# A change to a kernel

A Trainium2 kernel in raw Bass. Each change is traced through the code before it is run; then its result is given, and at the end why.

## The inputs

From the reference program:

~~~python
D_MODEL = 1024
BATCH = 1
SEQ = 256
DEPTH = 1
N_META = 16
HEAD_DIM = 64
MIX_WIDTH = D_MODEL
W_A = MIX_WIDTH // 2
W_B = MIX_WIDTH - W_A
N_HEADS_A = W_A // HEAD_DIM
N_HEADS_B = W_B // HEAD_DIM
CONV_A_WIDTH = 3
CONV_B_WIDTH = 31
IN_PROJ_WIDTH = 3 * W_A + 2 * W_B
D_FF = ((8 * D_MODEL // 3 + 255) // 256) * 256
RMS_EPS = 1e-6
LN_EPS = 1e-5
DEPTH_2 = 2
BLOCK = 128
EPS = 1e-6
SB_HEADS = 8
SW_HEADS = 8
SW_KV_HEADS = 2
SW_GROUP = SW_HEADS // SW_KV_HEADS
WINDOW = 128
SB_WIDTH = SB_HEADS * HEAD_DIM
SW_Q_WIDTH = SW_HEADS * HEAD_DIM
SW_KV_WIDTH = SW_KV_HEADS * HEAD_DIM
EVEN_SPLITS = [SB_WIDTH, SB_WIDTH, SB_WIDTH, SW_Q_WIDTH, SW_KV_WIDTH, SW_KV_WIDTH]
EVEN_IN_WIDTH = sum(EVEN_SPLITS)
EVEN_OUT_WIDTH = SB_WIDTH + SW_Q_WIDTH
REL_BUCKETS = 32
REL_MAX_DIST = 128
MLA_HEADS = 16
MLA_NOPE_DIM = 64
MLA_ROPE_DIM = 32
MLA_V_DIM = 64
MLA_Q_RANK = 384
MLA_KV_RANK = 256
MLA_DOWN_WIDTH = MLA_Q_RANK + MLA_KV_RANK + MLA_ROPE_DIM
ROPE_THETA = 10000.0
def setup_inputs(seed=0):
    out = dict(first_inputs(seed))
    for name, value in second_inputs(seed + 1).items():
        if name != "x":
            out[name + "_2"] = value
    return out
def setup_inputs(seed=0):
    import zlib
    import numpy as np
    out = dict(_drawn_inputs(seed))
    spreads = {}
    factors = {'conv_b_bias': 2.803,
     'ln_b_bias': 5.278,
     'attn_norm_2': 6.967,
     'ffn_norm_2': 4.388,
     'even_sinks_2': 8.0,
     'mla_q_norm_2': 8.0,
     'mla_kv_norm_2': 8.0,
     'final_norm_2': 2.839}
    for name, (base, spread) in spreads.items():
        noise = np.random.default_rng([zlib.crc32(name.encode()), seed]).standard_normal(out[name].shape)
        drawn = base * np.exp(spread * noise) if base else spread * noise
        out[name] = __import__('jax').numpy.asarray(drawn.astype(out[name].dtype))
    for name, factor in factors.items():
        out[name] = (out[name] * factor).astype(out[name].dtype)
    return out
~~~

## The kernel

This version passes the check below. Parts that the changes do not touch are left out, as marked.

~~~python
from contextlib import ExitStack
import concourse.bass as bass
import concourse.mybir as mybir
import numpy as np
from concourse.alu_op_type import AluOpType as ALU
F32, F32R, I32 = mybir.dt.float32, mybir.dt.float32r, mybir.dt.int32
ACT = mybir.ActivationFunctionType
P = 128
D = 1024
KT = D // P
T = 256
NB = T // P
META = 16
TM = T + META
# ... lines 15 to 50 left out
C_ID, C_MSB, C_MLA, C_FR, C_SG, C_PAR, C_TRI, C_OH, C_NM = 0, 128, 384, 640, 641, 642, 644, 772, 1155
# ... lines 52 to 57 left out
N_EARLY = 8
# ... lines 59 to 68 left out
def constants():
    c = np.zeros((P, C_END), np.float32)
    i = np.arange(P)
    c[:, C_ID:C_ID + P] = i[:, None] == i[None, :]
# ... lines 73 to 91 left out
def build(nc, a, out):
    ctx = ExitStack()
    with ctx:
# ... lines 95 to 101 left out
        x0f = sb("x0", [P, 2 * KT * TM], F32R)
        x1f = sb("x1", [P, 2 * KT * T], F32R)
        xi = x0f[:, :].rearrange("p (k a t) -> p k a t", a=2, t=TM)
# ... lines 105 to 113 left out
        con = sb("con", [P, C_TRI])
# ... lines 115 to 117 left out
        oner = sb("oner", [P, P], F32R)
# ... lines 119 to 121 left out
        rB = sb("rB", [P, TM])
# ... lines 123 to 133 left out
        bank = [ctx.enter_context(nc.psum_tensor(f"bank{i}", [P, 512], F32)) for i in range(8)]
# ... lines 135 to 147 left out
        gstage = un[0:N_EARLY, 4480:4480 + P]
# ... lines 149 to 155 left out
        va_ = [un[:, TM * j:TM * (j + 1)] for j in range(8)]
        b1 = [un[:, 8 * TM + T * j:8 * TM + T * (j + 1)] for j in range(2)]
# ... lines 158 to 163 left out
        GP = PAD + TM
        gb = un[:, 3072:3072 + CT * GP].rearrange("p (c t) -> p c t", t=GP)
        U0 = 3072 + CT * GP
        ub = un[:, U0:U0 + CT * TM].rearrange("p (c t) -> p c t", t=TM)
        Z0 = U0 + CT * TM
# ... lines 169 to 179 left out
        ident = con[:, C_ID:C_ID + P]
        ones = oner[:, :].bitcast(F32)
# ... lines 182 to 188 left out
        id_landed, gain_landed = sem("id_landed"), sem("gain_landed")
        misc_landed, out_landed = sem("misc_landed"), sem("out_landed")
        S = {}
        def g(name):
            if name not in S:
                S[name] = sem(name)
            return S[name]
# ... lines 196 to 219 left out
        def _(sp):
# ... lines 221 to 228 left out
            for j in range(20):
                if j == R:
                    sp.dma_start(con[:, P:C_TRI], a["shapes"][:, P:C_TRI]).then_inc(con_landed, 16)
# ... lines 232 to 324 left out
                         w[:, 0:D].rearrange("p (k h c) -> p k h c", k=KT, h=4))]
            n = DK[j % 3] * P if name.startswith("down") else D
            return [(src[:, 0:n], w[:, 0:n])]
        def acc_tile(stage, j):
            if stage == "out":
                return bank[j // 2][:, T * (j % 2):T * (j % 2 + 1)]
            return bank[(TILE0[stage] + j) % 4][:, 0:T]
        def stick_banks(i):
            return ((bank[4], bank[5]), (bank[6], bank[0]), (bank[2], bank[3]))[i % 3]
        def score_banks(base, i):
            if base == 0:
                return (bank[2], bank[3]) if i % 2 else (bank[6], bank[0])
            return (bank[2], bank[3]) if i % 2 else (bank[4], bank[5])
        def turn_bank(base, n):
            return (bank[4], bank[5])[n % 2] if base == 0 else (bank[6], bank[0])[n % 2]
        def out_bank(b, half):
            return (bank[4], bank[5], bank[6], bank[(TILE0["down2"] + 4) % 4])[2 * half + b]
        def acc_bank(ph, m):
            return acc_tile(PHASE[ph], m)
        EARLY = {("mo", 0): 4, ("mo", 1): 5}
        def wide_bank(stage, j):
            return bank[EARLY.get((stage, j), (TILE0[stage] + j) % 4)]
        def halves(stage, j):
            return wide_bank(stage, j)[:, 0:T], wide_bank(stage, j)[:, T:2 * T]
        def qk_offset(n):
            return (QA + T * n, KA_ + T * (n - 4), QB + T * (n - 8))[n // 4]
        def value_views(dst, vi, b, slot, par, window):
            half = slice(HD * par, HD * (par + 1))
            if window:
                return dst[:, b, NH + par:NH + 4:2, half], vt[vi % 2][:, 0:2 * HD].rearrange("p (h c) -> p h c", c=HD)
            return (dst[:, b, slot + par:slot + 4:2, half],
                    vt[vi % 2].rearrange("p (h c) -> p h c", c=HD)[:, par:4:2, :])
        def latent_values(dst, s, b, par):
            half = slice(HD * par, HD * (par + 1))
            src = acc_tile("ukv", 4 * s + 2 + b).rearrange("p (h c) -> p h c", c=HD)[:, par:4:2, :]
            return dst[:, b, 4 * s + par:4 * s + 4:2, half], src
        def pair_ready(pair):
            n = 2 * pair + 2
            return (g("sb_pv_done"), n) if n <= NH else (g("sm_pv_done"), n - NH)
        def pair_dst(pair):
            if pair < NH:
                return x1h[:, pair, :], x1l[:, pair, :]
            return x0h[:, pair - NH, 0:T], x0l[:, pair - NH, 0:T]
        def latent(c):
            return ("mla_q_norm_2", c, "q", c) if c < 3 else ("mla_kv_norm_2", c - 3, "kv", c - 3)
        def rot_buf(r):
            return [un[:, 1536 + T * (2 * (r % 3) + j):1536 + T * (2 * (r % 3) + j + 1)] for j in range(2)]
        GLU_STEP = {3: 0, 5: 1, 8: 2, 11: 3}
        TAP_STEP = (6, 9, 12, 15)
        DIAG_STEP = {1: 0, 2: 0, 3: 0, 4: 1, 5: 1, 6: 1, 8: 2, 9: 2, 10: 2, 11: 3, 12: 3, 13: 3}
        DIAG_LO_STEP = {2: 0, 4: 1}
        LIM = 3.1415925
        C1 = 6.28125
        C2 = float(np.floor((2 * np.pi - C1) * 2.0 ** 22) / 2.0 ** 22)
        TWO_PI = (C1, C2, float(2 * np.pi - C1 - C2))
        @block.tensor
        def _(pe):
            def mm3(o, w, x, first, last):
                pe.matmul(o, w[0], x[0], start=first, stop=False, skip_group_check=True)
                pe.matmul(o, w[0], x[1], start=False, stop=False, skip_group_check=True)
                return pe.matmul(o, w[1], x[0], start=False, stop=last, skip_group_check=True)
            def mm3_pair(os, ws, xs, first, last):
                for w_, x_, start, stop in ((0, 0, first, False), (0, 1, False, False), (1, 0, False, last)):
                    out = [pe.matmul(o, w[w_], x[x_], start=start, stop=stop, skip_group_check=True)
                           for o, w, x in zip(os, ws, xs)]
                return out
            def mm2(o, w, x, first, last):
                if not first:
                    pe.matmul(o[:, 0:T], w[1], x[:, 0], start=False, stop=False, skip_group_check=True)
                ins = pe.matmul(o[:, 0:2 * T], w[0], x, start=first, stop=last, skip_group_check=True)
                if first:
# ... lines 396 to 404 stand in the diff
                return bank[t % 4][:, 0:n]
            def kt_outer(stage, x, ready, n=T, c0=0, bank_free=None, nt=2, after=None, upper=None):
                s, t = SLOT0[stage], TILE0[stage]
                if bank_free:
                    pe.wait_ge(bank_free[0], bank_free[1] - 4 + nt)
                pe.wait_ge(lo_done, s + nt)
                for k in range(KT):
                    if k == 0 and upper:
                        upper()
                        ws = [wt((s + j) % R, 0) for j in range(nt)]
                        os = [acc(t + j, 2 * T if stage in WIDE else n) for j in range(nt)]
                        for w_, o in zip(ws, os):
                            for part in range(2):
                                pe.matmul(o[:, 0:n], w_[part], x[:, 0, 0, c0:c0 + n], start=part == 0, stop=False,
                                          skip_group_check=True)
                        ready(0)
                        for w_, o in zip(ws, os):
                            pe.matmul(o[:, T:2 * T] if stage in WIDE else o, w_[0], x[:, 0, 1, c0:c0 + n], start=False,
                                      stop=False, skip_group_check=True)
                        continue
                    ready(k)
                    if after and k:
                        after(k - 1)
                    for j in range(nt):
                        if stage in WIDE:
                            ins = mm2(acc(t + j, 2 * T), wt((s + j) % R, k * P), x[:, k], k == 0, k == KT - 1)
                        else:
                            ins = mm3(acc(t + j, n), wt((s + j) % R, k * P),
                                      (x[:, k, 0, c0:c0 + n], x[:, k, 1, c0:c0 + n]), k == 0, k == KT - 1)
                        if k == KT - 1:
                            ins.then_inc(prod, 1)
                if after:
                    after(KT - 1)
            def square_sum(name):
                def add(k):
                    pe.wait_ge(g("sq_done"), SQ0[name] + k + 1)
                    for b in range(NB):
                        ins = pe.matmul(bank[6][:, b:b + 1], sq[:, k % 2, b * P:(b + 1) * P], onec[:, 0:1],
                                        start=k == 0 and b == 0, stop=k == KT - 1, skip_group_check=True)
                    ins.then_inc(g("stat_sum_done") if k == KT - 1 else g("sq_summed"), 1)
                return add
            def tile8(s, r, t, x, n=T, c0=0, wide=False, between=None):
                pe.wait_ge(lo_done, s + 1)
                for k in range(KT):
                    if between and k == 5:
                        between()
                    if wide:
                        ins = mm2(acc(t, 2 * T), wt(r, k * P), x[:, k], k == 0, k == KT - 1)
                    else:
                        ins = mm3(acc(t, n), wt(r, k * P), (x[:, k, 0, c0:c0 + n], x[:, k, 1, c0:c0 + n]),
                                  k == 0, k == KT - 1)
                ins.then_inc(prod, 1)
            def stat_sum(n):
                name, c = SUMS[n]
                direct = name in LAST_DIRECT
                pe.wait_ge(g("ssq_done"), SS0[name] + c - (3 if direct else 1))
                pe.wait_ge(g("rB_done"), n + 1)
                if n == 0:
                    pe.wait_ge(g("lnt_done"), CT)
                for b in range(NB):
                    ins = pe.matmul(bank[7][:, b:b + 1], ssq[:, b * P:(b + 1) * P], onec[:, 0:1],
                                    start=b == 0, stop=b == NB - 1 and not direct, skip_group_check=True)
                if direct:
                    for m in (c - 2, c - 1):
                        pe.wait_ge(g("sq_done"), SQ0[name] + m + 1)
                        for b in range(NB):
                            ins = pe.matmul(bank[7][:, b:b + 1], sq[:, m % 2, b * P:(b + 1) * P], onec[:, 0:1],
                                            start=False, stop=b == NB - 1 and m == c - 1, skip_group_check=True)
                ins.then_inc(g("stat_sum_done"), 1)
            def stat_rows(n):
                pe.wait_ge(g("rstd_done"), n + 3)
                for b in range(NB):
# ... lines 477 to 489 stand in the diff
            def late_constants():
                pe.wait_ge(cwb_landed, 16)
                pe.wait_ge(g("res_copied"), KT)
                pe.transpose(bank[5][:, 0:KB * CT], cstage[0:KB * CT, :], con[0:KB * CT, C_ID:C_ID + KB * CT]).then_inc(g("cwb_turned"), 1)
                pe.wait_ge(vec_landed, 16 * (len(VEC) - 1))
                n = N_VROWS - N_EARLY
                pe.transpose(bank[6][:, 0:n], vstage[0:n, :], con[0:n, C_ID:C_ID + n]).then_inc(g("vec_turned"), 1)
                pe.wait_ge(misc_landed, 16 * 4)
                pe.matmul(bank[4][0:NH, 0:JJ], tab[:, :], onehot, start=True, stop=True).then_inc(g("tab_turned"), 1)
            def in_free(j):
                if j < 8:
                    pe.wait_ge(g("glu_in"), j + 1)
                elif j < 16:
                    pe.wait_ge(g("ch_in"), j - 8 + 1)
                else:
                    pe.wait_ge(g("b_in"), j - 16 + 1)
            def taps(i):
                pe.wait_ge(g("glu_lo"), i + 1)
                pe.wait_ge(g("diag_hi"), TAPS_PE * (i + 1))
                if i < 2:
                    pe.wait_ge(g("diag_lo"), i + 1)
                else:
                    pe.wait_ge(g("diag_low"), TAPS_PE * (i - 1))
                o = bank[4 + i][:, 0:T]
                if i == 0:
                    pe.wait_ge(g("tab_copied"), 1)
                elif i == 1:
                    pe.wait_ge(g("cwb_copied"), 1)
                elif i == 2:
                    pe.wait_ge(g("vec_copied"), 1)
                if i == 3:
                    pe.wait_ge(g("rB_done"), 1)
                for q in range(TAPS_PE):
                    k = KB - TAPS_PE + q
                    d = (TAPS_PE * (i % 2) + q) * P
                    x = (g_hi[:, i % 2, k:k + T], g_lo[:, i % 2, k:k + T])
                    ins = mm3(o, (arh[:, d:d + P], arl[:, d:d + P]), x, q == 0, q == TAPS_PE - 1)
                ins.then_inc(g("taps_done"), 1)
            def ln_sums(p_):
                for b in range(NB):
                    for i in range(CT):
                        src = zb if p_ == 0 else zsq
                        ins = pe.matmul(bank[7][:, b:b + 1], src[:, i, b * P:(b + 1) * P], onec[:, 0:1],
                                        start=i == 0 and b == 0, stop=i == CT - 1, skip_group_check=True)
                ins.then_inc(g("ln_sum"), 1)
            def ln_rows(factors):
                for b in range(NB):
                    ins = pe.matmul(bank[7][:, b * P:(b + 1) * P], factors[b].broadcast_to([P, P]), ident, start=b == 0,
                                    stop=b == NB - 1, skip_group_check=True)
# ... lines 539 to 544 stand in the diff
                w_ = t1 - t0
                ins = pe.matmul(bank[7][:, t0:t1], rstd[0:w_, q:q + 1].broadcast_to([w_, P]), ident[0:w_, 0:w_],
# ... lines 547 to 557 stand in the diff
                    tile8(j, j % R, j, xi, TM, 0)
                if j in TAP_STEP:
                    taps(TAP_STEP.index(j))
                if j == 18:
                    pe.wait_ge(g("z_done"), CT)
                    ln_sums(0)
            def out_part(s):
                p_, late = s % 4, s // 4
                pe.wait_ge(lo_done, SLOT0["out"] + s + 1)
                if not late:
                    pe.wait_ge(g("b_in"), p_ + 1)
                for q in range(4):
                    k = 4 * late + q
                    pe.wait_ge(g("mixl_done"), k + 1)
                    for m in range(2):
                        ins = mm3(acc_tile("out", 2 * p_ + m), wt((SLOT0["out"] + s) % R, q * 2 * P + m * P),
                                  (x1h[:, k, :], x1l[:, k, :]), k == 0 and m == 0, k == KT - 1)
                ins.then_inc(prod, 1)
            out_part(0)
            pe.wait_ge(g("mean_done"), 1)
            ln_rows([st[:, 0, 3 + b:4 + b] for b in range(NB)])
            out_part(1)
            pe.wait_ge(g("zsq_done"), CT)
            pe.wait_ge(g("zc_done"), CT)
            ln_sums(1)
            out_part(2)
            pe.wait_ge(g("rstd_done"), 2)
            ln_rows([rstd[:, b:b + 1] for b in range(NB)])
            out_part(3)
            def evac_sem(ph):
                if PHASE[ph] in ("out", "down0"):
                    return g("sq_done"), SQ0["y0" if ph == 0 else "y1"]
                return g("res_done"), 8 * ph
            def early(stage, x, ready, k0, k1):
                s = SLOT0[stage]
                pe.wait_ge(lo_done, s + 2)
                for k in range(k0, k1):
                    ready(k)
                    for j in range(2):
                        ins = mm2(wide_bank(stage, j), wt((s + j) % R, k * P), x[:, k], k == 0, k == KT - 1)
                        if k == KT - 1:
                            ins.then_inc(prod, 1)
            def square_stage(ph, x, ready, bank_free, begun=0):
                stage = PHASE[ph]
                if begun:
                    early(stage, x, ready, begun, KT)
                else:
                    kt_outer(stage, x, ready, bank_free=bank_free)
                sm, c0 = evac_sem(ph)
                s0, t0 = SLOT0[stage], TILE0[stage]
                for j in range(2, 4):
                    pe.wait_ge(bank_free[0], bank_free[1] - 3 + j)
                    tile8(s0 + j, (s0 + j) % R, t0 + j, x, wide=True)
                for j in range(4, 8):
                    pe.wait_ge(sm, c0 + j - 3)
                    tile8(s0 + j, (s0 + j) % R, t0 + j, x, wide=True)
            def gu_body(f, i, x, j0=0, j1=4, between=None):
                s0, t0 = SLOT0[f"gu{f}"], TILE0[f"gu{f}"]
                for j in range(j0, j1):
                    if not (isinstance(i, int) and i == 0):
                        pe.wait_ge(g("halves_added"), 4 * i + (2 * FT * f + j - 3))
                    tile8(s0 + 4 * i + j, (s0 + j) % R, t0 + j, x, wide=f"gu{f}" in WIDE, between=between)
            def gate_up(f, x, ph, bank_free, n):
                if f == 0:
                    kt_outer("gu0", x, x_ready(ph), bank_free=bank_free, nt=3, after=square_sum("x0"), upper=x_upper(ph))
                else:
                    kt_outer(f"gu{f}", x, x_ready(ph), bank_free=bank_free, upper=x_upper(ph))
                    stat_sum(n)
                pe.wait_ge(bank_free[0], bank_free[1])
                if f == 0:
                    gu_body(f, 0, x, 3, between=lambda: stat_rows(n))
# ... lines 629 to 634 left out
            def down_stage(f):
# ... lines 636 to 638 left out
                def body(i, first):
                    for m in range(4):
                        if first:
# ... lines 642 to 644 left out
                        for c in range(3):
                            pe.wait_ge(lo_done, s0 + 12 * i + 3 * m + c + 1)
                            for k in range(DK[c]):
                                kk = DS[c] + k
                                if first and m == 0:
                                    pe.wait_ge(g("hl_done"), FT * f + kk + 1)
                                w_ = wt((s0 + 3 * m + c) % R, k * P)
                                if f"down{f}" in WIDE and not (f == 2 and not first and m == 3):
# ... lines 653 to 664 left out
            pe.wait_ge(g("mats_done"), 4)
            spin(11, bank[5][:, 0:T])
            stat_sum(0)
            spin(9, bank[5][:, 0:T])
            stat_rows(0)
            spin(14, bank[5][:, 0:T])
            gate_up(0, x0, 0, (g("sq_done"), SQ0["y0"] + 8), 1)
            down_stage(0)
            spin(7, bank[5][:, 0:T])
            stat_sum(2)
            spin(9, bank[5][:, 0:T])
            stat_rows(2)
            spin(14, bank[5][:, 0:T])
# ... lines 678 to 680 left out
            for j in range(3, 8):
# ... lines 682 to 685 left out
                tile8(s0 + j, (s0 + j) % R, t0 + j, X, between=(lambda: stat_rows(3)) if j == 3 else None)
            def values(j, stage_slot, t, x, kts, cols, first, last):
                s = stage_slot
                pe.wait_ge(lo_done, s + 1)
                for b in range(NB):
                    for q, k in enumerate(kts):
                        ins = mm3(bank[(t + b) % 4][:, 0:cols],
                                  (x[:, k, 0, b * P:(b + 1) * P], x[:, k, 1, b * P:(b + 1) * P]),
                                  wt(s % R, q * cols, cols), first and q == 0, last and q == len(kts) - 1)
                ins.then_inc(prod, 1)
            HALVES = ((0, HD), (HD, 2 * HD))
            def sb_scores(i):
# ... lines 698 to 709 left out
                for z in zs:
                    pe.matmul(z[:, P:T + P], identr[:, :], maskr[:, :].unsqueeze(1).broadcast_to([P, NB, P]),
                              start=False, stop=True, skip_group_check=True).then_inc(g("sb_scores_done"), 1)
            def sb_sums(h):
# ... lines 714 to 716 left out
                for x in parts:
                    pe.matmul(c[:, T:A4], trir[:, :], x[:, T:A4], start=False, stop=False, skip_group_check=True)
                for x in parts:
                    pe.matmul(c[:, P:T], trir[:, :], x[:, P:T], start=False, stop=False, skip_group_check=True)
                for x in parts:
                    ins = pe.matmul(c[:, T + P:A4], oner[:, :], x[:, P:T], start=False, stop=True, skip_group_check=True)
# ... lines 723 to 730 left out
            for j in range(5):
# ... lines 732 to 738 left out
                tile8(s0 + 12 + j, (s0 + 12 + j) % R, t0 + 12 + j, X)
# ... lines 740 to 749 left out
            pe.wait_ge(g("mats_done"), 4)
            def turn(n, base):
# ... lines 752 to 756 left out
                if base == 0:
                    spin(4, tb[:, 0:T])
# ... lines 759 to 783 left out
            for t in range(2 * NH + 2):
# ... lines 785 to 792 left out
                if 0 <= t - 3 < NH:
                    h = t - 3
                    if h == 0:
                        spin(8, bank[7][:, 0:T])
                        pe.wait_ge(g("v_lo"), 4)
                    weighted(h, h, [w_[:, h % 2, :] for w_ in (wph, wpl)], h, g("w_lo"), h + 1, g("sb_pv_done"))
                if 1 <= t <= NH:
                    if t == 1:
                        spin(5, bank[7][:, 0:T])
# ... lines 802 to 817 left out
            tile8(s0 + 2, (s0 + 2) % R, t0 + 2, X, between=lambda: stat_rows(SUM_I["x3"]))
            tile8(s0 + 3, (s0 + 3) % R, t0 + 3, X)
            stat_sum(SUM_I["q"])
            pe.wait_ge(g("c_in"), 1)
            tile8(s0 + 4, (s0 + 4) % R, t0 + 4, X, between=lambda: stat_rows(SUM_I["q"]))
# ... lines 823 to 886 left out
            spin(12, bank[6][:, 0:T])
# ... lines 888 to 986 left out
        def _(act):
            act.dma_start(con[:, 0:P], a["shapes"][:, 0:P]).then_inc(id_landed, 16)
            act.dma_start(xin[0:META, 0, :], a["meta_tokens"]).then_inc(x_landed, 16)
            act.dma_start(gstage, a["pre_mix_norm"].rearrange("l (c p) -> (l c) p", p=P)).then_inc(gain_landed, 16)
# ... lines 991 to 1038 left out
                    if ph == 0 and m == 0:
                        act.wait_ge(g("lnt_done"), CT)
                    if m < KT - 1:
                        square(f"y{ph}", m, b)
                else:
                    operand(ph, m, f"x{ph}")
            def square_steps(ph):
                for m in range(KT):
                    if ph > 0:
                        hi(SLOT0[PHASE[ph]] + m + 3)
                    phase_product(ph, m)
                    if ph == 0 and m in (0, 2, 4):
                        hi(SLOT0["gu0"] + m // 2)
            def post_norm(ph):
                for m in range(KT):
                    operand(ph, m, f"x{ph}")
            def down_steps(f):
                ph, s0 = 2 * f + 1, SLOT0[f"down{f}"]
                for m in range(KT):
                    for c in range(3):
                        hi(s0 + 3 * m + c + 3)
                    phase_product(ph, m)
                    if f == 0 and m in (2, 5):
                        act.wait_ge(g("angle_done"), 1 if m == 2 else 2)
                        dst = sinb if m == 2 else cosb
                        act.activation(dst[:, :], posf, ACT.Sin).then_inc(g("sin_done"), 1)
            def swiglu_steps(f, n):
                s0, e0 = SLOT0[f"gu{f}"], EV0[f"gu{f}"]
                def loop_hi(i, q):
                    s = s0 + q
                    if isinstance(i, int):
                        return hi(s + 4 * i)
                    act.wait_ge(ld[s % R], 16 * i + 16 * (s // R + 1))
                    act.wait_ge(prod, 4 * i + (e0 + q - R + 1))
                    act.copy(whi[:, s % R, 0:D], raw[:, s % R, 0:D]).then_inc(hi_done, 1)
                def silu(i, kk):
                    J = 2 * i + (FT * f + kk)
                    act.wait_ge(g("g1_done"), J + 1)
                    if not (isinstance(J, int) and J < 2):
                        act.wait_ge(g("sw_done"), J - 1)
                    act.activation(sl[kk], g1[kk], ACT.Silu).then_inc(g("silu_done"), 1)
                def hidden(i, kk):
                    J = 2 * i + (FT * f + kk)
                    act.wait_ge(g("sw_done"), J + 1)
                    dst = hid[:, 2 * i + kk, 0] if isinstance(i, int) else arf[:, bass.ds(i * (4 * T) + 2 * kk * T, T)]
                    act.copy(dst, pr[kk]).then_inc(g("hh_done"), 1)
                def half(i, j):
                    act.wait_ge(prod, 4 * i + (e0 + j + 1))
                    act.copy(tmp[j], halves(f"gu{f}", j)[1]).then_inc(g("half_copied"), 1)
                def body(i):
                    loop_hi(i, 3)
                    half(i, 0)
                    loop_hi(i, 4)
                    half(i, 1)
                    loop_hi(i, 5)
                    if isinstance(i, int) and i == 0:
                        factor(n, rB[:, 0:T])
                    silu(i, 0)
                    half(i, 2)
                    loop_hi(i, 6)
                    hidden(i, 0)
                    half(i, 3)
                    silu(i, 1)
                    hidden(i, 1)
                body(0)
                with act.Fori(1, FT // 2 - 1) as i:
                    body(i)
                body(FT // 2 - 1)
            def x_hi(k):
                act.wait_ge(g("x_turned"), k + 1)
# ... lines 1109 to 1117 stand in the diff
            hi(2)
            act.wait_ge(x_landed, 48)
            for q in range(3):
                n = META if q == 0 else P
                if q > 0:
                    act.wait_ge(g("ssx_done"), q)
                act.activation(un[0:n, 3072:3072 + D], xin[0:n, q, :], ACT.Square, accum_out=st[0:n, 0, q:q + 1]).then_inc(g("ssx_done"), 1)
            hi(3)
            act.wait_ge(g("stat_rows_done"), 1)
            act.copy(rB[:, :], bank[7][:, 0:TM]).then_inc(g("rB_done"), 1)
            act.wait_ge(g("cwb_copied"), 1)
            act.copy(cwr[:, :], cwb[:, (KB - TAPS_PE) * CT:KB * CT]).then_inc(g("cwr_done"), 1)
            def glu_hi(i):
                act.wait_ge(g("G_done"), i + 1)
                if i >= 2:
                    act.wait_ge(g("taps_done"), i - 1)
                act.copy(g_hi[:, i % 2, :], gb[:, i, :]).then_inc(g("glu_hi"), 1)
            def mix_hi(i):
                act.wait_ge(g("ya_done"), i + 1)
                act.copy(x1h[:, i, :], b1[i % 2]).then_inc(g("mixh_done"), 1)
            for j in range(20):
                if j >= 1:
                    hi(j + 3)
                if j < 8 and j % 2:
                    p_ = j // 2
                    act.wait_ge(g("glu_in"), j + 1)
                    if p_ >= 2:
                        act.wait_ge(g("G_done"), p_ - 1)
                    act.activation(va_[4 + p_ % 2], va_[2 + p_ % 2], ACT.Sigmoid).then_inc(g("sg_done"), 1)
                if j in GLU_STEP:
                    glu_hi(GLU_STEP[j])
                if j >= 16:
                    mix_hi(j - 16)
                if j == 5:
                    act.wait_ge(con_landed, 16)
                    act.wait_ge(g("tri_landed"), 16)
                    act.copy(trir[:, :], tri).then_inc(g("mats_done"), 1)
                    act.copy(identr[:, :], ident).then_inc(g("mats_done"), 1)
                    act.copy(maskr[:, :], con[:, C_MSB:C_MSB + P]).then_inc(g("mats_done"), 1)
                if j == 8:
                    act.preload_act_table_set("silu_and_others")
                if j in DIAG_STEP:
                    i = DIAG_STEP[j]
                    if i >= 2:
                        act.wait_ge(g("taps_done"), i - 1)
                    act.wait_ge(g("cwr_done"), 1)
                    n3 = TAPS_PE // 3
                    part = sum(DIAG_STEP.get(j_) == i for j_ in range(j))
                    for q in range(n3 * part, n3 * (part + 1)):
                        d, c_ = (TAPS_PE * (i % 2) + q) * P, q * CT + i
                        act.activation(arh[:, d:d + P], ident, ACT.Copy, scale=cwr[:, c_:c_ + 1].bitcast(F32)).then_inc(g("diag_hi"), 1)
                        if i >= 2:
                            act.wait_ge(g("cw_split"), 1)
                            act.activation(arl[:, d:d + P], ident, ACT.Copy, scale=cwl[:, c_:c_ + 1]).then_inc(g("diag_low"), 1)
            hi(23)
            for i in range(CT):
                act.wait_ge(g("zc_done"), i + 1)
                act.activation(zsq[:, i, :], zb[:, i, :], ACT.Square).then_inc(g("zsq_done"), 1)
            hi(24)
            hi(25)
            hi(26)
            for i in range(CT):
                act.wait_ge(g("lnt_done"), i + 1)
                act.activation(sy[:, i, :], zb[:, i, :], ACT.Silu, bias=col("ln_b_bias", i)).then_inc(g("sy_done"), 1)
                act.wait_ge(g("sy_done"), i + 1)
                act.copy(x1h[:, CT + i, :], sy[:, i, :]).then_inc(g("yb_hi"), 1)
            hi(27)
            square_steps(0)
            post_norm(0)
            swiglu_steps(0, 1)
# ... lines 1188 to 1334 left out
            def rot_hi(r):
                act.wait_ge(g("rot_done"), r + 1)
                if r == 0:
                    for par in range(2):
                        o = MKR + T * par
                        ins = act.activation(arh[:, o:o + T], rot_buf(0)[0], ACT.Copy, scale=con[:, C_PAR + par:C_PAR + par + 1])
# ... lines 1341 to 1387 left out
        def _(v):
# ... lines 1389 to 1488 left out
            def rope_table(which):
                if which == 0:
# ... lines 1491 to 1493 left out
                    v.tensor_scalar(ang, posf, con[:, C_FR:C_FR + 1], None, ALU.mult).then_inc(own, 1)
                    v.wait_ge(own, tick())
                else:
                    v.wait_ge(g("sin_done"), 1)
                    v.tensor_scalar(sinb[:, :], sinb[:, :], con[:, C_SG:C_SG + 1], None, ALU.mult).then_inc(own, 1)
# ... lines 1499 to 1529 left out
                    v.tensor_tensor(wlo[:, s % R, 0:D], raw[:, s % R, 0:D], whi[:, s % R, 0:D].bitcast(F32),
                                    ALU.subtract).then_inc(lo_done, 1)
                def added(i, j):
                    kk = j // 2
                    J = 2 * i + (FT * f + kk)
                    if not (isinstance(J, int) and J < 2):
                        v.wait_ge(g("silu_done") if j % 2 == 0 else g("sw_done"), J - 1)
                    v.wait_ge(g("half_copied"), 4 * i + (2 * FT * f + j + 1))
                    v.tensor_tensor((g1, u1)[j % 2][kk], bank[(t0 + j) % 4][:, 0:T], tmp[j], ALU.add).then_inc(g("halves_added"), 1)
                def scaled(i, j):
                    kk = j // 2
                    v.wait_ge(g("halves_added"), 4 * i + (2 * FT * f + j + 1))
                    v.tensor_tensor((g1, u1)[j % 2][kk], (g1, u1)[j % 2][kk], rB[:, 0:T],
                                    ALU.mult).then_inc(g("g1_done") if j % 2 == 0 else g("u1_done"), 1)
                def product(i, kk):
                    J = 2 * i + (FT * f + kk)
                    v.wait_ge(g("silu_done"), J + 1)
                    v.wait_ge(g("u1_done"), J + 1)
                    if not (isinstance(J, int) and J < 2):
                        v.wait_ge(g("hl_done"), J - 1)
                    v.tensor_tensor(pr[kk], u1[kk], sl[kk], ALU.mult).then_inc(g("sw_done"), 1)
                def hidden_lo(i, kk):
                    J = 2 * i + (FT * f + kk)
                    v.wait_ge(g("hh_done"), J + 1)
                    if isinstance(i, int):
                        dst, h_ = hid[:, 2 * i + kk, 1], hid[:, 2 * i + kk, 0]
                    else:
                        dst, h_ = (arf[:, bass.ds(i * (4 * T) + (2 * kk + a_) * T, T)] for a_ in (1, 0))
                    v.tensor_tensor(dst, pr[kk], h_.bitcast(F32), ALU.subtract).then_inc(g("hl_done"), 1)
                def body(i):
                    loop_lo(i, 3)
                    if isinstance(i, int) and i == 0:
                        variance(n)
                        added(i, 0)
                        loop_lo(i, 4)
                        added(i, 1)
                        loop_lo(i, 5)
                        v.wait_ge(g("rB_done"), n + 2)
                        scaled(i, 0)
                    else:
                        added(i, 0)
                        loop_lo(i, 4)
                        scaled(i, 0)
                        added(i, 1)
                        loop_lo(i, 5)
                    scaled(i, 1)
                    product(i, 0)
                    added(i, 2)
                    loop_lo(i, 6)
                    scaled(i, 2)
                    hidden_lo(i, 0)
                    added(i, 3)
                    scaled(i, 3)
                    product(i, 1)
                    hidden_lo(i, 1)
                body(0)
                with v.Fori(1, FT // 2 - 1) as i:
                    body(i)
                body(FT // 2 - 1)
            v.memset(oner[:, :].bitcast(F32), 1.0).then_inc(g("mats_done"), 1)
            v.memset(onec[:, :], 1.0).then_inc(own, 1)
            tick()
            v.memset(mhalf[:, :], -0.5).then_inc(own, 1)
            tick()
            v.memset(var[:, :], 1.0).then_inc(own, 1)
            n_var = tick()
            v.wait_ge(g("gain_turned"), 1)
            v.tensor_copy(vec[:, N_VROWS - N_EARLY:N_VROWS], bank[7][:, 256:256 + N_EARLY]).then_inc(g("gain_copied"), 1)
            def x_lo(k):
                v.wait_ge(g("xt_hi"), k + 1)
                v.scalar_tensor_tensor(xi[:, k, 1], bank[k][:, 0:TM], col("pre_mix_norm", k),
# ... lines 1601 to 1611 stand in the diff
            x_keep(2)
            x_keep(3)
            lo(2)
            for k in range(4, KT):
                x_keep(k)
            v.wait_ge(g("ssx_done"), 3)
            v.wait_ge(own, n_var)
            v.tensor_scalar(var[0:META, 0:1], st[0:META, 0, 0:1], 1.0 / D, RMS_EPS, ALU.mult, ALU.add).then_inc(own, 1)
            tick()
            v.tensor_scalar(var[:, 1:3], st[:, 0, 1:3], 1.0 / D, RMS_EPS, ALU.mult, ALU.add).then_inc(g("var_done"), 1)
            v.memset(gb[:, :, 0:PAD], 0.0).then_inc(own, 1)
            tick()
            lo(3)
            v.wait_ge(g("cwb_turned"), 1)
            v.tensor_copy(cwb, bank[5][:, 0:KB * CT]).then_inc(g("cwb_copied"), 1)
            v.wait_ge(g("vec_turned"), 1)
            v.tensor_copy(vec[:, 0:N_VROWS - N_EARLY], bank[6][:, 0:N_VROWS - N_EARLY]).then_inc(g("vec_copied"), 1)
            v.wait_ge(con_landed, 16)
            v.wait_ge(g("tab_turned"), 1)
            v.tensor_tensor(wtab, bank[4][0:NH, 0:JJ], negm_w, ALU.add).then_inc(g("tab_copied"), 1)
            v.wait_ge(g("cwr_done"), 1)
            v.tensor_tensor(cwl, cwb[:, (KB - TAPS_PE) * CT:KB * CT], cwr[:, :].bitcast(F32), ALU.subtract).then_inc(g("cw_split"), 1)
            def evacuate(j):
                if j < 2:
                    v.wait_ge(g("rB_done"), 1)
                v.wait_ge(prod, ev("in", j))
                p_, q = (j // 2) % 4, j % 2
                src, factors, n = bank[j % 4], rB[:, 0:TM], TM
                if j < 8:
                    if p_ >= 2:
                        v.wait_ge(g("G_done"), p_ - 1)
                    dst, done = va_[2 * q + p_ % 2], g("glu_in")
                elif j < 16:
                    if p_ >= 2:
                        v.wait_ge(g("U_done"), p_ - 1)
                    else:
                        v.wait_ge(g("G_done"), CT)
                    dst, done = va_[2 * q + p_ % 2], g("ch_in")
                else:
                    i = j - 16
                    if i >= 2:
                        v.wait_ge(g("mixl_done"), i - 1)
                    dst, done, factors, n = b1[i % 2], g("b_in"), rB[:, META:TM], T
                v.tensor_tensor(dst, src[:, 0:n], factors, ALU.mult).then_inc(done, 1)
            def glu(i):
                v.wait_ge(g("sg_done"), i + 1)
                v.tensor_tensor(gb[:, i, PAD:GP], va_[i % 2], va_[4 + i % 2], ALU.mult).then_inc(g("G_done"), 1)
            def glu_low(i):
                v.wait_ge(g("glu_hi"), i + 1)
                v.tensor_tensor(g_lo[:, i % 2, :], gb[:, i, :], g_hi[:, i % 2, :].bitcast(F32), ALU.subtract).then_inc(g("glu_lo"), 1)
            cwl3 = cwl.rearrange("p (q i) -> p q i", i=CT)
            def diagonals_lo(i):
                if i >= 2:
                    v.wait_ge(g("taps_done"), i - 1)
                d = TAPS_PE * (i % 2) * P
                v.tensor_tensor(arl[:, d:d + TAPS_PE * P].rearrange("p (q n) -> p q n", n=P),
                                ident.unsqueeze(1).broadcast_to([P, TAPS_PE, P]),
                                cwl3[:, :, i:i + 1].broadcast_to([P, TAPS_PE, P]), ALU.mult).then_inc(g("diag_lo"), 1)
            KV_ = KB - TAPS_PE
            last = [0, 0]
            def tap(i, k):
                w_ = cwb[:, k * CT + i:k * CT + i + 1]
                x = gb[:, i, k:k + T]
                dst = zb[:, i, :] if k % 2 == 0 else sq[:, i % 2, :]
                if k == 0:
                    v.wait_ge(g("G_done"), i + 1)
                    if i == 0:
                        v.wait_ge(g("fbd_landed"), 16)
                    v.tensor_scalar(dst, x, w_, col("conv_b_bias", i), ALU.mult, ALU.add).then_inc(own, 1)
                elif k == 1:
# ... lines 1682 to 1838 left out
            def negated_scores(t, base):
# ... lines 1840 to 1843 left out
                for b, c0, c1 in ((0, 0, P), (1, P, A3)):
                    if base == 0:
                        bias, first = biasw[:, t, b * P + P - 1::-1], sinkn[:, t:t + 1]
                    else:
                        bias, first = con[:, C_MLA + (1 - b) * P:C_MLA + T], 3.0e38
                    z = score_banks(base, t // 2)[t % 2][:, T * b:T * b + c1 - c0]
                    v.tensor_tensor_reduce(at[t % 2][:, c0:c1], z, bias, -1.0, first,
# ... lines 1851 to 1905 left out
            def rot_lo(r):
                v.wait_ge(g("rp_hi"), r + 1)
                if r == 0:
                    for par in range(2):
                        o = MKR + T * par
                        ins = v.scalar_tensor_tensor(arl[:, o:o + T], rot_buf(0)[0], con[:, C_PAR + par:C_PAR + par + 1],
# ... lines 1912 to 2013 left out
~~~

## The check

Each version is built for the chip and then run in the instruction-level simulator with its race detector on. The run must end, and the outputs must be finite and agree with the reference within bounds. A version can fail by a data race, a semaphore race, a deadlock, NaN or inf, wrong values, a read of memory that it has not written, or a refusal by the build. The simulator fills memory that was never written with NaN and refuses most reads of bytes that still belong to an earlier tile.

## Change 1, to the kernel above

~~~diff
--- before.py
+++ after.py
@@ -396,9 +396,9 @@
                     ins = pe.matmul(o[:, 0:T], w[1], x[:, 0], start=False, stop=False, skip_group_check=True)
                 return ins
             spin_x = oner[:, :].unsqueeze(1).broadcast_to([P, NB, P])
-            def spin(n, o):
+            def spin(n, o, first=False):
                 for _ in range(n):
-                    pe.matmul(o, oner[:, :], spin_x, start=False, stop=False, skip_group_check=True)
+                    pe.matmul(o, oner[:, :], spin_x, start=first, stop=first, skip_group_check=True)
             def wt(r, c0, n=P):
                 return whi[:, r, c0:c0 + n], wlo[:, r, c0:c0 + n]
             def acc(t, n=T):
@@ -477,13 +477,18 @@
                     ins = pe.matmul(bank[7][:, b * P:(b + 1) * P], rstd[:, b:b + 1].broadcast_to([P, P]), ident,
                                     start=b == 0, stop=b == NB - 1, skip_group_check=True)
                 ins.then_inc(g("stat_rows_done"), 1)
+            pe.wait_ge(g("mats_done"), 1)
+            spin(30, bank[0][:, 0:T], True)
             pe.wait_ge(id_landed, 16)
-            pe.wait_ge(gain_landed, 16)
-            pe.transpose(bank[7][:, 256:256 + N_EARLY], gstage, con[0:N_EARLY, C_ID:C_ID + N_EARLY]).then_inc(g("gain_turned"), 1)
             pe.wait_ge(x_landed, 48)
             for k in range(KT):
+                if k == 1:
+                    pe.wait_ge(gain_landed, 16)
+                    pe.transpose(bank[7][:, 256:256 + N_EARLY], gstage, con[0:N_EARLY, C_ID:C_ID + N_EARLY]).then_inc(g("gain_turned"), 1)
                 if k == KT - 1:
                     pe.wait_ge(g("gain_copied"), 1)
+                else:
+                    spin(1, bank[k][:, 0:T], True)
                 pe.transpose(bank[k][:, 0:META], xin[0:META, 0, k * P:(k + 1) * P], con[0:META, C_ID:C_ID + META])
                 pe.transpose(bank[k][:, META:META + P], xin[:, 1, k * P:(k + 1) * P], ident)
                 pe.transpose(bank[k][:, META + P:TM], xin[:, 2, k * P:(k + 1) * P], ident).then_inc(g("x_turned"), 1)
@@ -539,6 +544,8 @@
                 ins.then_inc(g("ln_bcast"), 1)
             kt_outer("in", xi, lambda k: pe.wait_ge(g("xt_lo"), k + 1), TM, 0,
                      (g("res_copied"), 4), upper=lambda: pe.wait_ge(g("xt_hi"), 1))
+            pe.wait_ge(g("res_copied"), 3)
+            tile8(2, 2, 2, xi, TM, 0)
             pe.wait_ge(g("rstd_done"), 1)
             pe.wait_ge(g("res_copied"), KT)
             for q, (t0, t1) in enumerate(((0, META), (META, META + P), (META + P, TM))):
@@ -547,11 +554,9 @@
                                 start=q == 0, stop=q == 2, skip_group_check=True)
             ins.then_inc(g("stat_rows_done"), 1)
             late_constants()
-            for j in range(2, 20):
+            for j in range(3, 20):
                 if j >= 4:
                     in_free(j - 4)
-                else:
-                    pe.wait_ge(g("res_copied"), j + 1)
                 if j >= 16:
                     tile8(j, j % R, j, xi, T, META)
                 else:
@@ -1109,9 +1114,11 @@
                 act.activation(xi[:, k, 0], bank[k][:, 0:TM], ACT.Copy, scale=col("pre_mix_norm", k)).then_inc(g("xt_hi"), 1)
             act.preload_act_table_set("sigmoid_and_others")
             act.wait_ge(g("gain_copied"), 1)
-            for k in range(4):
-                x_hi(k)
+            x_hi(0)
+            x_hi(1)
             hi(0)
+            x_hi(2)
+            x_hi(3)
             hi(1)
             for k in range(4, KT):
                 x_hi(k)
@@ -1601,11 +1608,15 @@
                                        xi[:, k, 0].bitcast(F32), ALU.mult, ALU.subtract).then_inc(g("xt_lo"), 1)
             def x_keep(k):
                 v.tensor_copy(res[:, k, :], bank[k][:, META:TM]).then_inc(g("res_copied"), 1)
-            for k in range(4):
+            def x_keep_first(k):
+                v.wait_ge(g("x_turned"), k + 1)
+                x_keep(k)
+            for k in range(2):
+                x_keep_first(k)
                 x_lo(k)
-            x_keep(0)
-            x_keep(1)
             lo(0)
+            x_lo(2)
+            x_lo(3)
             lo(1)
             for k in range(4, KT):
                 x_lo(k)
~~~

### Trace

1. The hunks, in order.
- Hunk 1: `spin` gains `first`, passed as `start` and `stop`. Older calls keep False.
- Hunk 2: PE waits `mats_done` ≥ 1 and runs 30 spins into `bank[0][:, 0:T]`. The gain transpose into `bank[7][:, 256:264]` moves to k == 1. One spin into `bank[k][:, 0:T]` precedes the x transposes for k = 0..6.
- Hunk 3: `tile8(2, 2, 2, xi, TM, 0)` moves ahead of the `rstd_done` wait, behind `res_copied` ≥ 3. It touches bank 2, `lo_done` and `prod`.
- Hunk 4: the loop starts at j = 3, and the wait `res_copied` ≥ j + 1 goes.
- Hunk 5: ScalarE order becomes x_hi(0), x_hi(1), hi(0), x_hi(2), x_hi(3), hi(1).
- Hunk 6: VectorE runs `x_keep_first(k)` before `x_lo(k)` for k = 0, 1, behind `x_turned`. `x_lo(2)` and `x_lo(3)` follow `lo(0)`.

2. `mats_done` ≥ 1: can different increments meet it?
- Incrementers are `v.memset(oner..., 1.0).then_inc(g("mats_done"), 1)` and three ScalarE copies at j == 5.
- The ScalarE copies come after `act.wait_ge(g("gain_copied"), 1)`. That needs `gain_turned`, which PE raises after the new wait.
- Only the memset can take the count to 1, and the total of 4 is unchanged.

3. The spin operands.
- lhsT is `oner` [128, 128] F32R in SBUF. rhs is `spin_x` [P, NB, P], which gives 256 columns.
- The output is `bank[k][:, 0:256]`, 1 KiB of fp32 inside one bank.
- `oner` is written by the memset that the wait in step 2 covers. With `start=True` nothing old in PSUM is accumulated.

4. The spins against the transposes and the accumulation bits.
- For k = 0..6 the spin writes 128.0 to columns 0:256. The transposes then write 0:16, 16:144 and 144:272.
- The Trainium skill, "PSUM — Partial Sum Buffer", states that matmuls start and complete in program order, so PSUM writes land in issue order.
- It also states that a matmul without the first flag adds where the bit is set. A transpose without that flag would therefore add onto 128.0.
- The flag is not visible in `pe.transpose(...)`. The same page describes four transposes packed in one bank, each carrying the first flag, which overwrite.
- `late_constants` also transposes into `bank[5][:, 0:KB*CT]` after PE wrote those columns, so its transposes must overwrite.
- All 272 columns are rewritten, so no spin value survives.
- No reader is on bank k at that time: `x_hi(k)` waits `x_turned` ≥ k + 1, raised by the last transpose of trip k.

5. The moved gain transpose.
- k = 1: it waits `gain_landed` 16 and follows `id_landed` 16. It writes bank 7 columns 256:264.
- VectorE copies these out behind `gain_turned`. At k = 7 PE waits `gain_copied` ≥ 1 before writing bank 7 columns 0:272, and it does no spin there.
- Trips 1..6 touch other banks, so the copy has bank 7 to itself.

6. A cycle of waits?
- VectorE: gain_turned, then x_turned ≥ 1, keep(0), xt_hi ≥ 1, x_lo(0), and so on.
- ScalarE: gain_copied, then x_hi(0) on x_turned ≥ 1.
- PE raises x_turned 1 at k = 0 and gain_turned at k = 1 without depending on either engine beyond the memset.
- The bodies of `hi` and `lo` are left out. Slots 0 and 1 keep their relative order.
- The moved `tile8(2, ...)` waits `lo_done` ≥ 3 and `res_copied` ≥ 3. VectorE runs x_keep(2), x_keep(3), lo(2) before its `ssx_done` wait. ScalarE runs `hi(2)` before the squares and before its wait on `stat_rows_done`. Nothing there needs PE past this point, so the printed waits form no cycle.

7. `res_copied` counts.
- The increments come in the order keep 0, 1, 2, 3, 4..7, so value n still means banks 0..n−1 are kept.
- `kt_outer("in")` waits 4 − 4 + 2 = 2 before writing banks 0 and 1.
- Before the change, value 2 came after x_lo(0..3). Now value 2 is raised by keep(1), and x_lo(1) comes after it.

8. Does PE overwrite bank 1 while it is still being read?
- The code at k == 0 with `upper`: `pe.wait_ge(res_copied, 2)`, `pe.wait_ge(lo_done, s + nt)` = 2, then `xt_hi` ≥ 1. Matmuls then go into `acc(0)` and `acc(1)`.
- `lo_done` ≥ 2 is raised by `lo(1)`, which VectorE issues after x_lo(0..3). VectorE's queue is strict FIFO.
- x_lo(1) waited `xt_hi` ≥ 2, so x_hi(1) has finished as well. The `lo_done` wait closes this.

9. Tile 2 and the removed wait for tile 3.
- Tile 2 writes bank 2 behind `res_copied` ≥ 3, which is keep(2), issued after x_lo(2). It reads `xi` for k = 0..7, which `kt_outer` already awaited up to `xt_lo` ≥ 8.
- Tile 3 lost `res_copied` ≥ 4, but `pe.wait_ge(g("res_copied"), KT)` = 8 precedes the loop.
- `prod` increments keep the order 0, 1, 2, 3.

10. `x_keep_first(0)` against `x_hi(0)` on bank 0.
- ScalarE: `act.wait_ge(gain_copied, 1)`, `act.wait_ge(x_turned, 1)`, then it reads `bank[0][:, 0:272]`.
- VectorE: the gain copy raises `gain_copied`, then `v.wait_ge(x_turned, 1)`, then `tensor_copy` reads `bank[0][:, 16:272]`.
- `x_turned` is already 1 before `gain_turned` is raised. Both reads are therefore released by the end of the gain copy.
- Does any wait order the two? x_hi(0) does not wait on `res_copied`, and keep(0) does not wait on `xt_hi`. In the old order keep(0) came after x_lo(0), whose wait on `xt_hi` ≥ 1 ordered them; that edge is gone.
- The PSUM page states that any two engines on one bank and quadrant collide, a ScalarE read against a VectorE read included, and that colliding reads return wrong data.
- Both reads cover all 128 partitions of bank 0, so this pair is an unordered bank conflict.

11. Bank 1 has the same gap.
- keep(1) follows x_lo(0), so it follows x_hi(0) only.
- x_hi(1) is released by `x_turned` ≥ 2 and runs right after x_hi(0). keep(1) and x_hi(1) are unordered on bank 1.
- Banks 2..7 are safe: keep(k) follows x_lo(k), which waited `xt_hi` ≥ k + 1.
- On bank 0, x_lo(0) reads after x_hi(0) completes, and x_hi(1) is on bank 1 at that time.

12. Weighing.
- Semaphore counts, the spins, the moved transpose and tile 2 are each closed by a printed wait.
- The missing order between ScalarE and VectorE reads of banks 0 and 1 holds on every schedule, and it comes at the very start of the kernel.
- Both accesses are reads, so some doubt remains over whether the detector counts them.
- The check lists PSUM bank conflicts, and the two reads start together after `gain_copied`. The forecast is a bank conflict between `x_keep_first(0)` and `x_hi(0)`.

Verdict before the run: it fails with a data race (chance of passing: 35 in 100).

### Result

The version failed with a data race.

~~~text
PsumBankConflict: PSUM bank conflict (core 0): Activation READ(bank0) and the earlier DVE READ(bank0) both use PSUM bank 0, partitions 0-31, and nothing orders them: the earlier instruction is DVE instruction #6 and engine Activation is only synchronized with DVE instructions through #5.
Prior Instruction I-7949 : DVE TensorCopy wait:S[x_turned]>=1 out=[dt.float32@res_set:[[2048, 128], [1, 256]]] in=[dt.float32@bank0_set+16:[[512, 128], [1, 256]]]  update:S[res_copied]++1
Current Instruction I-6123 : ACT Activation wait:S[x_turned]>=1 out=[dt.float32r@x0_set:[[4352, 128], [1, 272]]] in=[dt.float32@bank0_set:[[512, 128], [1, 272]], 0, dt.float32@vec_set+93:[[101, 128], [1, 1]], 0] func=ActivationFunctionType.Copy  update:S[xt_hi]++1
~~~

## Trying a fix

Steps 10 and 11 found this: DVE I-7949 is `x_keep_first(0)`, ACT I-6123 is `x_hi(0)`, both on bank 0 after `x_turned` ≥ 1. DVE #6 follows the gain copy, #5. Each early keep needs `xt_hi` ≥ k + 1, which also covers bank 1.

~~~diff
--- before.py
+++ after.py
@@ -1610,5 +1610,5 @@
                 v.tensor_copy(res[:, k, :], bank[k][:, META:TM]).then_inc(g("res_copied"), 1)
             def x_keep_first(k):
-                v.wait_ge(g("x_turned"), k + 1)
+                v.wait_ge(g("xt_hi"), k + 1)
                 x_keep(k)
             for k in range(2):
~~~

`xt_hi` ≥ k + 1 is raised by `x_hi(k)`, which itself waited `x_turned` ≥ k + 1, so each early keep follows both the transposes and the ScalarE read. No cycle arises: ScalarE runs `x_hi(0)` and `x_hi(1)` without waiting for a keep, and no count changes. The remaining risk is a fault in the new spins or the moved tile 2 that the stop at bank 0 hid; the traced waits make this less likely. Chance of passing: 88 in 100.

The patched version passed the check.

The pass bears out the missing order on bank 0; bank 1 was never reported alone, and the patched version was not run on a chip. The patch cures the fault. It gives up the overlap of `x_keep_first(k)` with `x_hi(k)` on one bank, but keeps each early copy ahead of `x_lo(k)`. With `x_turned` ≥ k + 1 back in `x_keep_first(k)`, a wait on `res_copied` ≥ k + 1 before `x_hi(k)`, for k = 0, 1, would be another place; both waits together would deadlock. "#5" for the gain copy fits the printed VectorE lines, but assumes none is left out before them.

## Why change 1 failed

The rule comes from the Trainium skill, "PSUM — Partial Sum Buffer": two engines may not use one bank and 32-partition quadrant at once, read against read included.

Before the change, `x_lo(k)` stood ahead of `x_keep(k)`, and its `v.wait_ge(g("xt_hi"), k + 1)` held VectorE until ScalarE's read was complete.

A chip is exposed to the same fault: that page states that overlapping reads raise `PSUM_COLLISION` and mostly return wrong data. This kernel on a chip: not run.

The trace in hindsight. Step 10 decided it, with the right pair, bank and lost `xt_hi` edge.

Step 6 is false in "without depending on either engine beyond the memset": PE also waits on `id_landed`, `gain_landed` and `x_landed`, and ScalarE issues the printed DMAs that raise them (for `x_landed`, 16 of the 48; the rest is left out). These three DMAs are its first printed instructions, so no cycle follows from them.

The message settles step 12's doubt: the detector counts read against read. Step 12 is false in "The check lists PSUM bank conflicts": the printed check names data races and does not name bank conflicts. Step 11's bank 1 conflict is not reported, and the patched version orders that pair too.

Step 12 is also false in "each closed by a printed wait": step 4 closes the spins against the transposes by PE's program order and the inferred overwrite, with no wait between them.

Step 4 inferred the transpose flag. Steps 6 and 8 rested on the left-out `hi` and `lo`, and step 8 on `SLOT0` too. The patched version keeps the spins and the moved tile, which clears them in the simulator only.

To carry over. When an engine's access to a PSUM bank is moved, check that a wait, direct or through a chain, still orders it against every other engine's access to that bank and quadrant, read or write. Two readers that each wait only on the writer's semaphore are unordered against each other.
